# A change to a kernel

A Trainium2 kernel in Tile. Each change is traced through the code before it is run; then its result is given, and at the end why.

## The inputs

From the reference program:

~~~python
D_MODEL = 1024
BATCH = 1
SEQ = 256
DEPTH = 2
DEC_BATCH = 1
DEC_SEQ = 256
PAST_LEN = 128
N_MIXERS = 4
D_FF = 2816
RMS_EPS = 1e-6
CONV_K = 5
SSD_D_INNER = 2 * D_MODEL
SSD_HEAD_DIM = 64
SSD_N_HEADS = SSD_D_INNER // SSD_HEAD_DIM
SSD_N_GROUPS = 8
SSD_D_STATE = 128
SSD_CHUNK = 128
SSD_CONV_DIM = SSD_D_INNER + 2 * SSD_N_GROUPS * SSD_D_STATE
SSD_IN_DIM = SSD_D_INNER + SSD_CONV_DIM + 2 * SSD_N_HEADS
GDN_N_K_HEADS = 8
GDN_N_V_HEADS = 16
GDN_HEAD_K = 128
GDN_HEAD_V = 128
GDN_CHUNK = 64
GDN_QK_DIM = GDN_N_K_HEADS * GDN_HEAD_K
GDN_V_DIM = GDN_N_V_HEADS * GDN_HEAD_V
GDN_CONV_DIM = 2 * GDN_QK_DIM + GDN_V_DIM
GDN_IN_DIM = GDN_CONV_DIM + GDN_V_DIM + 3 * GDN_N_V_HEADS
ATT_N_HEADS = 16
ATT_N_KV_HEADS = 4
ATT_HEAD_DIM = D_MODEL // ATT_N_HEADS
ATT_WINDOW = 128
ATT_QKV_DIM = (ATT_N_HEADS + 2 * ATT_N_KV_HEADS) * ATT_HEAD_DIM
ROPE_THETA = 10000.0
RWKV_HEAD = 64
RWKV_N_HEADS = D_MODEL // RWKV_HEAD
RWKV_DECAY_LORA = 64
RWKV_AAA_LORA = 64
~~~

The reference program's inputs, by name, type and shape:

~~~text
x_prompt: float32 [1, 256, 1024]
x_sample: float32 [1, 256, 1024]
ffn1_norm: float32 [2, 1024]
ffn1_w_gu: float32 [2, 1024, 5632]
ffn1_w_down: float32 [2, 2816, 1024]
mix_norm: float32 [2, 1024]
ffn2_norm: float32 [2, 1024]
ffn2_w_gu: float32 [2, 1024, 5632]
ffn2_w_down: float32 [2, 2816, 1024]
ssd_w_in: float32 [1, 1024, 6208]
ssd_conv_w: float32 [1, 5, 4096]
ssd_conv_b: float32 [1, 4096]
ssd_a_log: float32 [1, 2, 32]
ssd_dt_bias: float32 [1, 2, 32]
ssd_d: float32 [1, 32]
ssd_norm: float32 [1, 2048]
ssd_w_out: float32 [1, 2048, 1024]
gdn_w_in: float32 [1, 1024, 6192]
gdn_conv_w: float32 [1, 5, 4096]
gdn_conv_b: float32 [1, 4096]
gdn_a_log: float32 [1, 2, 16]
gdn_dt_bias: float32 [1, 2, 16]
gdn_norm: float32 [1, 128]
gdn_w_out: float32 [1, 2048, 1024]
att_w_qkv: float32 [0, 1024, 1536]
att_sinks: float32 [0, 16]
att_w_out: float32 [0, 1024, 1024]
rwkv_x_mu: float32 [0, 6, 1024]
rwkv_w_rkv: float32 [0, 3, 1024, 1024]
rwkv_w0: float32 [0, 2, 1024]
rwkv_w1: float32 [0, 2, 1024, 64]
rwkv_w2: float32 [0, 2, 64, 1024]
rwkv_a0: float32 [0, 1024]
rwkv_a1: float32 [0, 1024, 64]
rwkv_a2: float32 [0, 64, 1024]
rwkv_g1: float32 [0, 1024, 128]
rwkv_g2: float32 [0, 128, 1024]
rwkv_k_k: float32 [0, 1024]
rwkv_k_a: float32 [0, 1024]
rwkv_r_k: float32 [0, 1024]
rwkv_lnx_w: float32 [0, 1024]
rwkv_lnx_b: float32 [0, 1024]
rwkv_w_out: float32 [0, 1024, 1024]
final_norm: float32 [1024]
~~~

## The kernel

This version passes the check below. Parts that the changes do not touch are left out, as marked.

~~~python
from contextlib import ExitStack
import numpy as np
import concourse.bass as bass
from concourse import mybir
F32 = mybir.dt.float32
F32R = mybir.dt.float32r
AF = mybir.ActivationFunctionType
ALU = mybir.AluOpType
P = 128
NT = 512
NF = 22
NP = 4
EPS = 1e-6
C_ID, C_ONE, C_TRI, C_OFF, C_I4, C_IND = 0, 128, 256, 640, 896, 928
N_CONST = 932
N_GAIN = 56
def bc(ap, axis, n):
    a = ap.unsqueeze(axis)
    s = list(a.shape)
    s[axis] = n
    return a.to_broadcast(s)
class Trunk:
    def __init__(self, tc, es, I):
        self.tc, self.nc, self.I = tc, tc.nc, I
        nc = self.nc
        pool = lambda name, bufs, **kw: es.enter_context(tc.tile_pool(name=name, bufs=bufs, **kw))
        self.cp = pool("const", 1)
        self.xp = pool("resid", 8)
        self.xnp = pool("xnorm", 8)
        self.wr = pool("wraw", 3)
        self.wh = pool("whi", 3)
        self.wl = pool("wlo", 3)
        self.tmp = pool("tmp", 2)
        self.dram = pool("dram", 1, space=bass.MemoryType.DRAM)
        self.pm = pool("pmm", 3, space=bass.MemoryType.PSUM)
        n = I["par"].shape[1]
        self.par = self.cp.tile([P, n], F32, name="par")
        nc.sync.dma_start(self.par[:, 0:N_GAIN], I["par"][:, 0:N_GAIN])
        self.mhalf = self.cp.tile([P, 1], F32, name="mhalf")
        nc.gpsimd.memset(self.mhalf[:], -0.5)
        self.i4 = None
        self.zero = self.cp.tile([P, 1], F32, name="zero")
        nc.scalar.activation(self.zero[:], self.mhalf[:], AF.Copy, scale=0.0)
    def constants(self):
        nc, I = self.nc, self.I
        self.cst = self.cp.tile([P, N_CONST], F32, name="cst")
        nc.sync.dma_start(self.cst[:, 0:C_TRI], I["cst"][:, 0:C_TRI])
        nc.sync.dma_start(self.par[:, N_GAIN:], I["par"][:, N_GAIN:])
        nc.sync.dma_start(self.cst[:, C_TRI:], I["cst"][:, C_TRI:])
        self.row = self.cp.tile([P, 256], F32, name="row")
        nc.sync.dma_start(self.row[:], I["rows"].to_broadcast([P, 256]))
    def rounded(self):
        if self.i4:
            return
        nc = self.nc
        self.i4 = self.cp.tile([P, 32], F32R, name="i4")
        nc.scalar.activation(self.i4[:], self.c(C_I4, 32), AF.Copy)
    def c(self, at, n):
        return self.cst[:, at:at + n]
    BUFS = dict(acc=1, X=4, rstd=1, qk0=1, zb=4)
    def t(self, name, shape=(P, NT), dtype=F32, pool=None, tag=None):
        tag = tag or name
        return (pool or self.tmp).tile(list(shape), dtype, name=name, tag=tag, bufs=self.BUFS.get(tag, 2))
    def split(self, src, scale, pool, tag, name, bufs=None, into=None):
        nc = self.nc
        if pool is self.xnp:
            both = pool.tile([P, 2 * NT], F32R, name=name, tag=tag)
            into = both[:, 0:NT], both[:, NT:]
        h, l = into or (pool.tile([P, NT], F32R, name=name + n, tag=tag, **({"bufs": bufs} if bufs else {})) for n in "hl")
        if scale is None:
            nc.scalar.activation(h[:], src, AF.Copy)
            nc.vector.tensor_tensor(l[:], src, h[:].bitcast(F32), op=ALU.subtract)
        else:
            self.anchor = nc.scalar.activation(h[:], src, AF.Copy, scale=scale).ins
            nc.vector.scalar_tensor_tensor(l[:], src, scale, h[:].bitcast(F32), op0=ALU.mult, op1=ALU.subtract)
        return h, l
    def sumsq(self, x, t, acc):
        nc = self.nc
        sq = self.t("sq")
        nc.scalar.activation(sq[:], x, AF.Square)
        if t == 0:
            nc.gpsimd.tensor_copy(acc[:], sq[:])
        else:
            nc.gpsimd.tensor_tensor(acc[:], acc[:], sq[:], op=ALU.add)
    def rstd(self, sums, n, tag="rstd", pool=None, between=None):
        nc = self.nc
        ps = pool.tile([P, NT], F32, name="pn", tag="g") if pool else self.pm.tile([P, NT], F32, name="pn", tag="mm")
        for k, sq in enumerate(sums):
            for c in range(4):
                self.last = nc.tensor.matmul(ps[:, c:c + 1], sq[:, c * P:c * P + P], self.c(C_ONE, 1), start=(k, c) == (0, 0),
                                             stop=(k, c) == (len(sums) - 1, 3)).ins
        if between:
            with self.tc.issue_after(self.last):
                between()
        sm = lambda nm: self.tmp.tile([P, 4], F32, name=nm, tag=nm, bufs=1)
# ... lines 96 to 103 left out
        for c in range(4):
            self.last = nc.tensor.matmul(ps[:, c * P:c * P + P], r[:, c:c + 1].to_broadcast([P, P]), self.c(C_ID, P), start=True, stop=True).ins
        if tag is None:
            return ps
        out = self.t(tag)
        nc.scalar.copy(out[:], ps[:])
        return out
    def stats(self, x, tag="rstd", between=None):
        acc = self.t("acc")
        for t in range(7):
            self.sumsq(x[t][:], t, acc)
        sq = self.t("sq")
        self.nc.scalar.activation(sq[:], x[7][:], AF.Square)
        return self.rstd([acc, sq], 1024, tag, between=between)
    def plain(self, x, g):
        return [self.split(x[t][:], self.par[:, g + t:g + t + 1], self.xnp, "xn", f"xn{t}") for t in range(8)]
    def start(self, x, feed, plain, names, **kw):
        g = self.multiply(feed, plain, names[0], **kw)
        for _ in range(3):
            next(g)
        ps = []
        r = self.stats(x, between=lambda: ps.append(self.run(g)))
        with self.tc.issue_after(self.last):
            ps.append(self.run(self.multiply(feed, plain, names[1], **kw)))
        return r, *ps
    def normed(self, x, g, r):
        parts = []
        for t in range(8):
            u = self.t("t")
            (self.nc.gpsimd if t % 3 == 2 else self.nc.vector).tensor_tensor(u[:], x[t][:], r[:], op=ALU.mult)
            parts.append(self.split(u[:], self.par[:, g + t:g + t + 1], self.xnp, "xn", f"xn{t}"))
        return parts
    def halves(self, panels, between=None):
        nc = self.nc
        def loads():
            for src in panels:
                for k1 in range(0, src.shape[1], 8):
                    m = min(8, src.shape[1] - k1)
                    raw = self.wr.tile([P, m, P], F32, tag="w", name="wr")
                    if between and src is panels[0]:
                        nc.sync.dma_start(raw[:, 0:4], src[:, 0:4, :])
                        between(0)
                        nc.sync.dma_start(raw[:, 4:8], src[:, 4:8, :])
                        between(1)
                    else:
                        nc.sync.dma_start(raw[:], src[:, k1:k1 + m, :])
                    for k0 in range(0, m, 4):
                        n = min(4, m - k0)
                        h = self.wh.tile([P, n, P], F32R, tag="w", name="wh")
                        l = self.wl.tile([P, n, P], F32R, tag="w", name="wl")
                        r = raw[:, k0:k0 + n, :]
                        nc.scalar.activation(h[:], r, AF.Copy)
                        nc.vector.tensor_tensor(l[:], r, h[:].bitcast(F32), op=ALU.subtract)
                        yield h, l, n
        def feed(ahead):
            while ahead is not None:
                now, ahead = ahead, next(g, None)
                yield now
        g = loads()
        return feed(next(g))
    def multiply(self, feed, parts, name, K=None, pool=None, tag="mm"):
        p = (pool or self.pm).tile([P, NT], F32, name=name, tag=tag)
        K, k = K or len(parts), 0
        while k < K:
            h, l, n = next(feed)
            for q in range(n):
                a, b = parts[k]
                mm = self.nc.tensor.matmul
                mm(p[:], h[:, q, :], a[:], start=k == 0, stop=False)
                mm(p[:], h[:, q, :], b[:], start=False, stop=False)
                mm(p[:], l[:, q, :], a[:], start=False, stop=k == K - 1)
                k += 1
                yield 0.64
        return p
    def product(self, src, parts, name):
        return self.run(self.multiply(self.halves([src]), parts, name))
    @staticmethod
    def run(g):
        while True:
            try:
                next(g)
            except StopIteration as e:
                return e.value
    @staticmethod
    def weave(*streams):
        live = [[b, g, (e - b) / c] for g, c, b, e in streams]
        while live:
            s = min(live, key=lambda s: s[0])
            try:
                s[0] += next(s[1]) * s[2]
            except StopIteration:
                live.remove(s)
    def ffn(self, x, g, wgu, wd, load=None):
        nc, tc = self.nc, self.tc
        feed = self.halves([wgu[j, :, s] for j in range(NP) for s in range(2)], load)
        parts = self.plain(x, g)
        f32 = lambda a: a.bitcast(F32)
        tt, stt, act = nc.vector.tensor_tensor, nc.vector.scalar_tensor_tensor, nc.scalar.activation
        with tc.tile_pool(name="hid", bufs=10, reuse_waits="tile") as hp:
            hid = []
            with tc.tile_pool(name="form", bufs=6, reuse_waits="tile") as fp, \
                    tc.tile_pool(name="quad", bufs=3, reuse_waits="tile") as qp, \
                    tc.tile_pool(name="pgu", bufs=5, space=bass.MemoryType.PSUM, reuse_waits="tile") as pp:
                for j in range(NP):
                    if j == 0 and not load:
                        rstd, pg, pu = self.start(x, feed, parts, ("pg", "pu"), pool=pp, tag="pa")
                    else:
                        pg = self.run(self.multiply(feed, parts, "pg", pool=pp, tag="pa"))
                        pu = self.run(self.multiply(feed, parts, "pu", pool=pp, tag="pa"))
                    if j == 0 and load:
                        self.constants()
                        rstd = self.stats(x)
                    a = self.t("t")
                    b = self.t("v")
                    tt(a[:], pg[:], rstd[:], op=ALU.mult)
                    act(a[:], a[:], AF.Silu)
                    stt(b[:], pu[:], -1.0, rstd[:], op0=ALU.mult, op1=ALU.mult)
                    tt(b[:], b[:], a[:], op=ALU.mult)
                    h = hp.tile([P, 2, NT], F32R, name=f"h{j}", tag="p", bufs=NP)
                    self.split(b[:], None, None, None, None, into=(h[:, 0], h[:, 1]))
                    hid.append((h[:, 0], h[:, 1]))
                    if j == 0:
                        forms = self.forms(x, g, rstd, hp, fp)
                        next(forms)
                F = [None] * 7
                prep = self.quads(wgu, qp)
                ahead = next(prep)
                held = []
                for q in range((NF - NP) // 2):
                    sb = lambda n, tag: self.t(n, (P, 2, 256), tag=tag)
                    v = hp.tile([P, 2, 2, 256], F32, name="hq", tag="h")
                    for n in range(7):
                        if F[n] is None:
                            F[n] = next(forms)
                        (h, l), ahead = ahead, next(prep, None)
                        p, (fh, fl) = pp.tile([P, 2, 256], F32, name=f"p{n}", tag="pa"), F[n]
                        for e in range(2):
                            for k in range(4):
                                mm = nc.tensor.matmul
                                mm(p[:, e], h[:, e, k, :], fh[:, k, :], start=(e, k) == (0, 0), stop=False)
                                mm(p[:, e], h[:, e, k, :], fl[:, k, :], start=False, stop=False)
                                mm(p[:, e], l[:, e, k, :], fh[:, k, :], start=False, stop=(e, k) == (1, 3))
                        if n == 0:
                            a = sb("a", "t")
                            act(a[:], p[:], AF.Copy)
                        elif n == 1:
                            p7 = p
                        elif n == 2:
                            tt(v[:, 1], p[:], a[:], op=ALU.add)
                            tt(v[:, 0], p7[:], v[:, 1], op=ALU.add)
                        elif n == 3:
                            tt(a[:], p[:], a[:], op=ALU.add)
                            g1 = sb("g1", "sq")
                            act(g1[:], a[:], AF.Silu)
                        elif n == 4:
                            b = sb("b", "v")
                            tt(b[:], p[:], v[:, 1], op=ALU.add)
                            tt(v[:, 1], p[:], v[:, 0], op=ALU.add)
                        elif n == 5:
                            tt(v[:, 0], p[:], v[:, 0], op=ALU.add)
                            tt(v[:, 0], v[:, 0], g1[:], op=ALU.mult)
                        else:
                            tt(b[:], p[:], b[:], op=ALU.add)
                            g2 = sb("g2", "sq")
                            act(g2[:], b[:], AF.Silu)
                            tt(v[:, 1], v[:, 1], g2[:], op=ALU.mult)
                    held.append(v)
            with tc.tile_pool(name="hhi", bufs=len(held), reuse_waits="tile") as hh:
                for v in held:
                    h, l = (pool.tile([P, 2, 2, 256], F32R, name="hh", tag="h") for pool in (hh, hp))
                    act(h[:], v[:], AF.Copy)
                    tt(l[:], v[:], f32(h[:]), op=ALU.subtract)
                    hid += [(h[:, :, e, :], l[:, :, e, :]) for e in range(2)]
                cut = (0, 8, 16, NF)
                feed = self.halves([wd[m][:, a:b, :] for a, b in zip(cut, cut[1:]) for m in range(2)] + [wd[m] for m in range(2, 8)])
                first = [self.multiply(feed, hid, "pd") for _ in range(2)]
                for a, b in zip(cut, cut[1:3]):
                    for f in first:
                        for _ in range(a, b):
                            next(f)
                for m in range(8):
                    p = self.run(first[m] if m < 2 else self.multiply(feed, hid, "pd"))
                    stt(x[m][:], p[:], -0.5, x[m][:], op0=ALU.mult, op1=ALU.add)
    def forms(self, x, g, r, hp, fp):
        nc = self.nc
        tt, stt = nc.vector.tensor_tensor, nc.vector.scalar_tensor_tensor
        b11, b12, b21, b22, t1, t2, t3 = (hp.tile([P, 4, 256], F32, name=n, tag="h")[:] for n in
                                          ("b11", "b12", "b21", "b22", "t1", "t2", "t3"))
        for n in range(2):
            for t in range(8):
                s = slice(256 * n, 256 * n + 256)
                stt((b11, b12, b21, b22)[2 * (t // 4) + n][:, t % 4, :], x[t][:, s], self.par[:, g + t:g + t + 1], r[:, s],
                    op0=ALU.mult, op1=ALU.mult)
        def parts(src, n):
            pool, tag = (fp, "f") if n < 3 else (self.xnp, "xn")
            h, l = (pool.tile([P, 4, 256], F32R, name=f"f{n}{c}", tag=tag) for c in "hl")
            nc.scalar.activation(h[:], src, AF.Copy)
            tt(l[:], src, h[:].bitcast(F32), op=ALU.subtract)
            return h, l
        f0 = parts(b11, 0)
        tt(t3, b22, b12, op=ALU.subtract)
        f1 = parts(t3, 1)
        tt(t1, b11, b12, op=ALU.subtract)
        stt(t2, t1, -1.0, b22, op0=ALU.mult, op1=ALU.subtract)
        f2 = parts(t2, 2)
        yield
        yield f0
        yield f1
        yield f2
        yield parts(b21, 3)
        yield parts(t1, 4)
        stt(t2, t2, -1.0, b21, op0=ALU.mult, op1=ALU.subtract)
        yield parts(t2, 5)
        yield parts(b22, 6)
    def quads(self, wgu, qp):
        nc = self.nc
        tt = nc.vector.tensor_tensor
        def load(j, s, k, pool, tag):
            raw = pool.tile([P, 2, 4 * P], F32, name="wq", tag=tag)
            nc.sync.dma_start(raw[:], wgu[j:j + 2, :, s, k:k + 4, :].rearrange("j p k c -> p j (k c)"))
            return raw[:]
        def parts(src):
            h, l = (qp.tile([P, 2, 4, P], F32R, name="q" + c, tag="q" + c) for c in "hl")
            v = src.rearrange("p e (k c) -> p e k c", k=4)
            nc.scalar.activation(h[:], v, AF.Copy)
            tt(l[:], v, h[:].bitcast(F32), op=ALU.subtract)
            return h, l
        for j in range(NP, NF, 2):
            g1 = load(j, 0, 0, self.wr, "w")
            u1 = load(j, 1, 0, qp, "qa")
            u2 = load(j, 1, 4, self.wr, "w")
            s1, s2 = (qp.tile([P, 2, 4 * P], F32, name=n, tag="qs", bufs=2)[:] for n in ("s1", "s2"))
            yield parts(g1)
            tt(s1, u1, u2, op=ALU.add)
            tt(u1, u1, g1, op=ALU.add)
            yield parts(u1)
            tt(s2, s1, g1, op=ALU.add)
            yield parts(s2)
            g2 = load(j, 0, 4, qp, "qa")
            yield parts(g2)
            yield parts(s1)
            yield parts(u2)
            tt(s2, s2, g2, op=ALU.add)
            yield parts(s2)
    def conv_silu(self, p, cw, cb, ct, out):
        nc = self.nc
        a = self.t("v")
        u3 = p[:].rearrange("p (q l) -> p q l", q=2)
        a3 = a[:].rearrange("p (q l) -> p q l", q=2)
        w = lambda k: cw[:, ct * 5 + k:ct * 5 + k + 1]
        nc.scalar.activation(a[:], p[:], AF.Identity, scale=w(2), bias=cb[:, ct:ct + 1])
        for k in (0, 1, 3, 4):
            s = k - 2
            lo, hi = max(0, -s), 256 - max(0, s)
            nc.vector.scalar_tensor_tensor(a3[:, :, lo:hi], u3[:, :, lo + s:hi + s], w(k), a3[:, :, lo:hi],
                                           op0=ALU.mult, op1=ALU.add)
        u = self.t("t")
        nc.scalar.activation(u[:], a[:], AF.Tanh)
        out = a[:] if out is None else out
        nc.vector.scalar_tensor_tensor(out, u[:], 1.0, a[:], op0=ALU.add, op1=ALU.mult)
        return out
    def halve(self, at, n, name):
        t = self.cp.tile([P, n], F32, name=name)
        self.nc.vector.tensor_scalar_mul(t[:], self.par[:, at:at + n], 0.5)
        return t
    def softplus(self, out, v, alloc):
        nc = self.nc
        e, d, s2, q = (alloc(n) for n in ("spe", "spd", "sps", "spq"))
        nc.scalar.activation(e[:], v, AF.Abs)
        nc.scalar.activation(e[:], e[:], AF.Exp, scale=-1.0)
        E = nc.gpsimd
        line = lambda o, i, a, b: E.tensor_scalar(o[:], i[:], a, b, op0=ALU.mult, op1=ALU.add)
# ... lines 376 to 387 left out
    def steps(self, p, r, n, nh, bias, al, wk, pp, sp):
        nc = self.nc
        raw = wk.tile([P, NT], F32, name="raw", tag=self.rtag, bufs=self.BUFS.get(self.rtag, 2))
        nc.vector.tensor_tensor(raw[0:n, :], p[0:n, :], r[0:n, :], op=ALU.mult)
        pt = pp.tile([P, 4, P], F32, name="pt", tag="t", bufs=self.tb)
# ... lines 393 to 403 left out
        ea = self.dp.tile([P, 64], F32, name="ea", tag="ea")
        with self.tc.issue_after(self.anchor):
            nc.scalar.activation(ea[:], al, AF.Exp)
        nc.vector.tensor_scalar(ea[:], ea[:], -1.0, None, op0=ALU.mult)
        nc.vector.tensor_tensor(use(g[:]), dt[:], row(ea[:]), op=ALU.mult)
        return dt, g, pt
    def cumsums(self, g, fac, wk, pp, edges=True):
        nc = self.nc
        pc = pp.tile([P, NT], F32, name="pc", tag="t", bufs=self.tb)
# ... lines 413 to 416 left out
        G = wk.tile([64, NT], F32, name="G", tag=self.rtag, bufs=self.BUFS.get(self.rtag, 2))
        nc.scalar.copy(G[:], pc[0:64, :])
        self.gs = []
        self.gd = self.dram.tile([2, 64, 4, P], F32, name="gd")
        if edges:
            ge = self.dp.tile([P, 2, 2, P], F32R, name="ge", tag="ge")
            with self.tc.issue_after(self.anchor):
                nc.scalar.activation(ge[:], bc(bc(self.zero[:], 1, 2), 1, 2).to_broadcast([P, 2, 2, P]), AF.Copy)
        for d in range(2):
            Gd = G[32 * d:32 * d + 32, :]
            t = self.dp.tile([72, NT], F32R, name=f"gs{d}", tag=f"gs{d}")
            nc.scalar.activation(t[0:32, :], Gd, AF.Copy)
            nc.vector.tensor_tensor(t[32:64, :], Gd, t[0:32, :].bitcast(F32), op=ALU.subtract)
            with self.tc.issue_after(self.anchor):
                nc.scalar.activation(t[64:72, :].rearrange("p (c l) -> p c l", c=4), bc(self.cst[64:72, C_IND:C_IND + 4], 2, P), AF.Copy)
            nc.sync.dma_start(self.gd[d].rearrange("r c s -> r (c s)"), t[0:64, :].bitcast(F32))
            for e in range(2 if edges else 0):
                src = t[32 * e:32 * e + 32, :].bitcast(F32).rearrange("p (q c l) -> p q c l", q=2, c=2)[:, :, 1 - d, :]
                nc.scalar.activation(ge[64 * e + 32 * d:64 * e + 32 * d + 32, :, 1 - d, :], src, AF.Copy)
            self.gs.append(t)
        self.ge = ge if edges else None
        pw = pp.tile([P, 2, 2, 32], F32, name="pw", tag="t", bufs=self.tb)
        w = self.dp.tile([P, 2, 2, 32], F32, name="Wtok", tag="Wtok")
        at = lambda a, d: a[:].rearrange("p (q c) h -> p q c h", q=2)[:, :, d, 32 * d:32 * d + 32]
# ... lines 441 to 450 left out
    def pairs(self, i, wk):
        R = self.t("Lr", (72, 2, 2, P), tag="sq")
        nc = self.nc
        nc.sync.dma_start(R[0:64], bc(self.I["hot"][:, 2 * i:2 * i + 2, :], 1, 2))
        for d in range(2):
            for e in range(2):
                r = 32 * e + 2 * i
                nc.sync.dma_start(R[64 + 4 * e:68 + 4 * e, d], self.gd[d, r:r + 2].rearrange("r c s -> c r s"))
        L = wk.tile([72, 2, 2, P], F32R, name="L", tag="L", bufs=self.lb)
        nc.scalar.activation(L[:], R[:], AF.Copy)
        return L
    def decay(self, L, v, E, pp):
        nc = self.nc
        ps = []
        for d in range(2):
            p = pp.tile([P, NT], F32, name="pg", tag="g")
            nc.tensor.matmul(p[:], L[:, d, v, :], self.gs[d][:], start=True, stop=True)
            ps.append(p)
        e = E[:].rearrange("p c l -> p (c l)")
        nc.scalar.copy(e, ps[0][:])
        nc.vector.tensor_tensor(e, e, ps[1][:], op=ALU.min)
        nc.scalar.activation(e, e, AF.Exp)
    def border(self, h, out, pp):
        p = pp.tile([P, NT], F32, name="pe", tag="g")
        self.nc.tensor.matmul(p[:], self.i4[:, h:h + 1].to_broadcast([P, P]), self.ge[:].rearrange("p q c l -> p (q c l)"),
                              start=True, stop=True)
        self.nc.scalar.activation(out, p[:], AF.Exp)
    def ssd(self, x, o):
        self.rounded()
        nc, tc, I = self.nc, self.tc, self.I
# ... lines 481 to 487 left out
        with tc.tile_pool(name="y", bufs=16, reuse_waits="tile") as yp:
            ys = [None] * 16
            with tc.tile_pool(name="dec", bufs=1, reuse_waits="tile") as self.dp, \
                    tc.tile_pool(name="work", bufs=2, reuse_waits="tile") as wk, \
                    tc.tile_pool(name="ps", bufs=2, space=bass.MemoryType.PSUM, reuse_waits="tile") as pp:
                bs, cs, xs, cc, ls, zs = {}, {}, {}, {}, {}, {}
                def conv(kind, n, p, r=None):
                    ct = {"B": 16, "C": 24, "X": 0}[kind] + n
                    out = self.t(kind, pool=wk)
                    if r:
                        nc.vector.tensor_tensor(out[:], p[:], r[:], op=ALU.mult)
                        p = out
                    self.conv_silu(p, cw, cb, ct, out[:])
                    {"B": bs, "C": cs, "X": xs}[kind][n] = out
                def gate(_, t, p, r=None):
                    zs[t] = self.t("zb", pool=wk)
                    if r:
                        nc.vector.tensor_tensor(zs[t][:], p[:], r[:], op=ALU.mult)
                        p = zs[t]
                    self.silu2(zs[t][:], p)
                    if ys[t] is not None:
                        gated(t)
                def gated(t):
                    nc.gpsimd.tensor_tensor(ys[t][:], ys[t][:], zs[t][:], op=ALU.mult)
                    self.sumsq(ys[t][:], t, acc)
# ... lines 513 to 516 left out
                def dense(js):
                    for k, n in js:
                        p = yield from self.multiply(feed, parts, "p" + k)
                        if k == "z":
                            gate(k, n, p)
                        else:
                            conv(k, n, p)
# ... lines 524 to 528 left out
                sp = lambda nm, shape=[P, 4, 64]: self.dp.tile(shape, F32, name=nm, tag=nm)
# ... lines 530 to 534 left out
                def products(g):
                    cc[g] = CF, CB, CO = [self.t(n, (P, 2, 2, P), pool=wk) for n in ("CF", "CB", "CO")]
                    B, C = bs.pop(g), cs.pop(g)
                    for a in range(2):
                        pc = pp.tile([P, 2, 256], F32, name="pcb", tag="t", bufs=self.tb)
# ... lines 540 to 544 left out
                        nc.vector.tensor_tensor(CB[:, :, a, :], dg, bc(tri(1), 1, 2), op=ALU.mult)
                        nc.scalar.copy(CO[:, :, 1 - a, :], pc[:, :, (1 - a) * P:(2 - a) * P])
                        yield 0.85
                def scan(ti):
                    CF, CB, CO = cc[ti // 2]
                    X = xs.pop(ti)
                    L = ls.pop(ti)
                    pt = pp.tile([P, 4, P], F32, name="pxt", tag="t", bufs=self.tb)
                    for c in range(4):
                        nc.tensor.transpose(pt[:, c, :], X[:, c * P:c * P + P], self.c(C_ID, P))
                    XT = self.t("XT", (P, 4, P), pool=wk)
                    nc.scalar.copy(XT[:], pt[:])
                    XW = self.t("XW", (P, 4, P), pool=wk)
                    for hh in range(2):
# ... lines 559 to 563 left out
                    for hh in range(2):
# ... lines 565 to 569 left out
                        E = self.t("E", (P, 4, P), pool=wk)
# ... lines 571 to 574 left out
                        for c in range(4):
                            nc.scalar.activation(m2[:, c, :], flat(CB)[:, c, :], AF.Copy, scale=dtt[:, c, 32 + h:33 + h])
                        nc.gpsimd.tensor_tensor(m[:], m[:], m2[:], op=ALU.add)
                        nc.vector.tensor_tensor(m[:], m[:], E[:], op=ALU.mult)
# ... lines 579 to 584 left out
                    py = pp.tile([P, 4, P], F32, name="py", tag="y", bufs=1)
# ... lines 586 to 591 left out
                    Y = yp.tile([P, NT], F32, name=f"y{ti}", tag="y")
# ... lines 593 to 598 left out
                def part(t):
                    pool, tag = (self.xnp, "xn") if t < 8 else (wk, ("B", "C", "CF", "X")[t - 8]) if t < 12 else (yp, "y")
                    yz.append(self.split(ys[t][:], self.par[:, o["ssd_norm"] + t:o["ssd_norm"] + t + 1], pool, tag, f"yz{t}",
                                         self.BUFS.get(tag, 2) if pool is wk else None))
# ... lines 603 to 606 left out
                def last(js):
                    yield from dense(js)
                    for t in range(14):
                        part(t)
                        yield 0.0
                    for a, b in zip(cut, cut[1:3]):
                        for m in range(NS):
                            if a == 0:
                                started.append(self.multiply(outs, yz, "po", 16, *((None, "mm") if m < 3 else (pp, "g"))))
                            for k in range(a, b):
                                yield next(started[m])
                self.run(dense(rounds[0]))
                for i in range(8):
                    js = rounds[i + 1]
                    self.weave((dense(js), 5.2 * len(js), 0.0, 1.0) if i < 7 else (last(js), 5.2 * len(js) + 9 * NS, 0.0, 1.0),
                               (products(i), 1.7, 0.1, 0.15),
                               *((scan(2 * i + v), 5.4, 0.1 + 0.4 * v, 0.1 + 0.4 * v + 0.45) for v in range(2)))
                for t in (14, 15):
                    part(t)
                r2 = self.rstd([acc], 2048, "rstd", pp)
                for m in range(8):
                    p = self.run(started[m] if m < NS else self.multiply(outs, yz, "po"))
                    a = self.t("t")
                    nc.vector.tensor_tensor(a[:], p[:], r2[:], op=ALU.mult)
                    (nc.vector if m > 5 else nc.gpsimd).tensor_tensor(x[m][:], x[m][:], a[:], op=ALU.add)
    def silu2(self, out, p):
        nc = self.nc
        a = self.t("t")
        nc.scalar.activation(a[:], p[:], AF.Tanh, scale=0.5)
        nc.vector.scalar_tensor_tensor(out, a[:], 1.0, p[:], op0=ALU.add, op1=ALU.mult)
    def gdn(self, x, o):
        nc, tc, I = self.nc, self.tc, self.I
        self.tb, self.rtag, self.lb = 3, "qk0", 1
        plain = self.plain(x, o["mix_norm"] + 8)
        cw = self.halve(o["gdn_cw"], 160, "cw")
        cb = self.halve(o["gdn_cb"], 32, "cb")
        gh = self.halve(o["gdn_norm"], 1, "gh")
        W = lambda t: I["gdn_w"][t]
        park, opark, zpark = (self.dram.tile([n, P, NT], F32, name=nm) for n, nm in ((8, "park"), (16, "opark"), (16, "zpark")))
        alt = lambda s: bc(self.c(C_TRI + 128 * s, 256), 1, 2)
        half = lambda a: a[:].rearrange("p (q c) l -> p q (c l)", q=2)
        flat = lambda a: a[:].rearrange("p c l -> p (c l)")
        with tc.tile_pool(name="dec", bufs=1, reuse_waits="tile") as self.dp, \
                tc.tile_pool(name="work", bufs=2, reuse_waits="tile") as wk, \
                tc.tile_pool(name="ps", bufs=2, space=bass.MemoryType.PSUM, reuse_waits="tile") as pp:
            T4 = lambda name, bufs=1, dtype=F32, tag=None: wk.tile([P, 4, P], dtype, name=name, tag=tag or name, bufs=bufs)
            VV = lambda name: T4(name, 5, tag="vv")
            PT = lambda name, shape=(P, 4, P): pp.tile(list(shape), F32, name=name, tag="t", bufs=self.tb)
            sm = lambda name, shape, bufs=2: wk.tile([P] + shape, F32, name=name, tag=name, bufs=bufs)
            ks, qs, sy, cu, vt, os_ = {}, {}, {}, {}, {}, {}
            edge = [self.dp.tile([P, 4, P], F32, name=f"edge{hh}", tag=f"edge{hh}") for hh in range(2)]
            for e in edge:
                nc.gpsimd.memset(e[:], 0.0)
            self.full = [self.dram.tile([2, 8, P + 1, P], F32, name=n)[:] for n in ("dt", "dtt")]
            for f in self.full:
                for n in range(4):
                    nc.sync.dma_start(f[n // 2, 4 * (n % 2):4 * (n % 2) + 4, 0:P].rearrange("m s c -> s m c"), edge[n % 2][:])
            def systems(i):
                kT = ks[i]
                pt = PT("pkt")
                for c in range(4):
                    nc.tensor.transpose(pt[:, c, :], kT[:, c * P:c * P + P], self.c(C_ID, P))
                kt = T4("ktok", 3)
                nc.scalar.copy(kt[:], pt[:])
                n, r, a, s2 = sm("kn", [4]), sm("kr", [4]), sm("ka", [4]), sm("ks", [4], 3)
                dump = self.t("sq")
                for c in range(4):
                    nc.scalar.activation(dump[:, 0:P], kt[:, c, :], AF.Square, accum_out=n[:, c:c + 1])
                nc.vector.tensor_scalar(n[:], n[:], EPS, None, op0=ALU.add)
                nc.gpsimd.tensor_tensor(r[:], n[:], self.mhalf[:].to_broadcast([P, 4]), op=ALU.pow)
                nc.vector.tensor_tensor(a[:], r[:], r[:], op=ALU.mult)
                nc.vector.tensor_tensor(a[:], a[:], n[:], op=ALU.mult)
                nc.vector.tensor_scalar(a[:], a[:], -0.5, 1.5, op0=ALU.mult, op1=ALU.add)
                nc.vector.tensor_tensor(r[:], r[:], a[:], op=ALU.mult)
                nc.vector.tensor_tensor(s2[:], r[:], n[:], op=ALU.mult)
                nc.vector.tensor_tensor(r[:], r[:], r[:], op=ALU.mult)
                bk = sm("bk", [4, 2], 3)
                nc.vector.tensor_tensor(bk[:], beta[:, :, 2 * i:2 * i + 2], bc(r[:], 2, 2), op=ALU.mult)
                bw = sm("bw", [4, 2], 3)
                nc.vector.tensor_tensor(bw[:], bk[:], wend[:, :, :, 2 * i:2 * i + 2].rearrange("p q d v -> p (q d) v"), op=ALU.mult)
                N = wk.tile([P, 8, P], F32, name="N", tag="N", bufs=2)
                Es = []
                sy[i] = N, Es, kt, s2, bk, bw
                L = self.pairs(i, wk)
                yield 0.43
                for v in range(2):
                    E = self.xp.tile([P, 4, P], F32, name="E", tag="x")
                    self.decay(L, v, E, pp)
                    Es.append(E)
                    yield 0.43
                pk = PT("pkk")
                for c in range(4):
                    nc.tensor.matmul(pk[:, c, :], kT[:, c * P:c * P + P], kT[:, c * P:c * P + P], start=True, stop=True)
                for v in range(2):
                    for c in range(4):
                        nc.vector.scalar_tensor_tensor(N[:, 4 * v + c, :], pk[:, c, :], bk[:, c, v:v + 1], Es[v][:, c, :],
                                                       op0=ALU.mult, op1=ALU.mult)
                yield 0.87
                cu[i] = self.bases(N, wk)
            def scores(i):
                pq = PT("pqk")
                for c in range(4):
                    nc.tensor.matmul(pq[:, c, :], ks[i][:, c * P:c * P + P], qs[i][0][:, c * P:c * P + P], start=True, stop=True)
                qk = [T4("qk0"), T4("qk1")]
                for s in range(2):
                    nc.vector.tensor_tensor(half(qk[s]), half(pq), alt(s), op=ALU.mult)
                return qk
            def chain(i, v, qk):
# ... lines 715 to 717 left out
                U = lambda s, c: u4[:, c % 2 if s else 1 - c % 2, c, :]
                def K(s):
                    k = T4("K", 4, tag="mk")
                    nc.vector.tensor_tensor(k[:], qk[s][:], E[:], op=ALU.mult)
                    return k
# ... lines 723 to 727 left out
                for c in range(4):
                    nc.scalar.activation(vd[:, c, :], p1[:, c, :], AF.Copy, scale=bw[:, c, v:v + 1])
                v1 = VV("v1")
                nc.vector.tensor_tensor(v1[:], p1[:], bb, op=ALU.mult)
# ... lines 732 to 735 left out
                S = T4("S", 2)
                nc.scalar.copy(S[:], pS[:])
                yield 0.87
                p2 = PT("p2")
# ... lines 740 to 745 left out
                O = T4("o", 5)
                for c in range(4):
                    nc.scalar.activation(O[:, c, :], p4[:, c, :], AF.Copy, scale=egt[:, c, h:h + 1])
                for c in range(4):
                    nc.vector.scalar_tensor_tensor(rh[:, c, :], p2[:, c, :], egt[:, c, h:h + 1], V[:, c, :], op0=ALU.mult, op1=ALU.subtract)
# ... lines 751 to 772 left out
            def norms(i):
                r = self.inv_rows(os_[i][2], wk)
                yield 1.74
                for v in range(2):
                    O, h = os_[i][v], 2 * i + v
                    Z = self.t("zb", tag="v")
                    nc.sync.dma_start(Z[:], zpark[h])
                    for c in range(4):
                        nc.scalar.activation(O[:, c, :], O[:, c, :], AF.Copy, scale=r[:, c, v:v + 1])
                    yield 0.43
                    pt = PT("pot")
# ... lines 784 to 791 left out
            def normal(p, into):
                nc.vector.tensor_tensor(into[:], p[:], r[:], op=ALU.mult)
                return into
            def key(i, p):
                ks[i] = f = wk.tile([P, NT], F32, name="kq", tag="kq", bufs=6)
                self.conv_silu(normal(p, f), cw, cb, 8 + i, f[:])
            def query(i, p):
                f = wk.tile([P, NT], F32, name="kq", tag="kq", bufs=6)
                self.conv_silu(normal(p, f), cw, cb, i, f[:])
                sq = self.t("sq")
                nc.scalar.activation(sq[:], f[:], AF.Square)
                def late():
                    pn = pp.tile([P, 4, 2], F32, name="pss", tag="g")
                    self.colsums(pn, 0, sq)
                    qe = sm("qe", [4], 3)
                    nc.vector.tensor_scalar(qe[:], pn[:, :, 0], 128.0 * EPS, 128.0 * EPS * EPS, op0=ALU.mult, op1=ALU.add)
                    qs[i] = f, qe
                return late
            def value(h, p):
                vf = self.conv_silu(normal(p, self.t("vq", tag="t")), cw, cb, 16 + h, None)
                def late():
                    pt = p[:].rearrange("p (c l) -> p c l", c=4)
                    for c in range(4):
                        nc.tensor.transpose(pt[:, c, :], vf[:, c * P:c * P + P], self.c(C_ID, P))
                    V = self.xp.tile([P, 4, P], F32, name="vt", tag="x")
                    for c in range(4):
                        nc.scalar.activation(V[:, c, :], pt[:, c, :], AF.Copy, scale=sy[h // 2][3][:, c:c + 1])
                    vt.setdefault(h // 2, []).append(V)
                return late
            def zgate(h, p):
                a, z = self.t("t"), normal(p, self.t("v"))
                nc.scalar.activation(a[:], z[:], AF.Tanh, scale=0.5)
                nc.vector.scalar_tensor_tensor(z[:], a[:], 1.0, z[:], op0=ALU.add, op1=ALU.mult)
                nc.sync.dma_start(zpark[h], z[:])
# ... lines 826 to 832 left out
            def prepare(t, O=None):
                if O is None:
                    O = self.t("ob", tag="t")[:]
                    nc.sync.dma_start(O, opark[t])
                pool, tag, bufs = ((self.xnp, "xn", None) if t < 8 else (wk, ("CT", "CU")[t // 10], (3, 4)[t // 10]) if t < 12 else
                                   (wk, "kq", 6) if t < 13 else (self.xp, "x", None) if t < 14 else (wk, ("mk", "vv")[t - 14], (4, 5)[t - 14]))
                if 8 <= t < 12:
                    wide = pool.tile([P, 1024], F32R, name=f"oz{t}", tag=tag, bufs=bufs)
                    gated[t] = self.split(O, gh[:], None, None, None, into=[wide[:, n:n + NT] for n in (0, NT)])
                else:
                    gated[t] = self.split(O, gh[:], pool, tag, f"oz{t}", bufs)
            wo = I["gdn_out"]
            NS = 5
# ... lines 846 to 848 left out
            def begin():
                for t in range(8, 12):
                    prepare(t)
                    yield 0.0
                for a, b in zip(cut, cut[1:3]):
                    for m in range(NS):
                        if a == 0:
                            started.append(self.multiply(outs, gated, "po", 16, *((None, "mm") if m < 3 else (pp, "g"))))
                        for k in range(a, b):
                            yield next(started[m])
            def dense(js):
                late = None
                for j in js:
                    g, n = self.multiply(feed, plain, "p" + j[0]), 0
                    while True:
# ... lines 864 to 868 left out
                        n += 1
                        if n == 2 and late:
                            late()
                            late = None
# ... lines 873 to 881 left out
            sp = lambda nm, shape=[P, 4, 64]: wk.tile([P, 4, 64], F32, name=nm, tag="bs", bufs=5) if len(shape) == 3 else wk.tile(shape, F32, name=nm, tag="sp" + nm, bufs=1)
            _, gtok, pt = self.steps(p, r, 96, 16, self.row[:, 128:192], self.row[:, 192:256], wk, pp, sp)
            beta = self.dp.tile([P, 4, 16], F32, name="beta", tag="beta")
            nc.scalar.activation(beta[:], pt[:, :, 64:80], AF.Exp, scale=-1.0)
            nc.vector.tensor_scalar(beta[:], beta[:], 1.0, None, op0=ALU.add)
            nc.vector.reciprocal(beta[:], beta[:])
            wend = self.cumsums(gtok, None, wk, pp, False)
            egt = self.dp.tile([P, 4, 16], F32, name="egt", tag="egt")
# ... lines 890 to 914 left out
            for m in range(8):
# ... lines 916 to 918 left out
                x[m] = self.xp.tile([P, NT], F32, name=f"xg{m}", tag="x")
                nc.vector.tensor_tensor(x[m][:], p[:], back[:], op=ALU.add)
    def colsums(self, ps, n, sq):
        for c in range(4):
            self.nc.tensor.matmul(ps[:, c, n:n + 1], sq[:, c * P:c * P + P], self.c(C_ONE, 1), start=True, stop=True)
    def inv_rows(self, v, wk):
        nc = self.nc
        r, a = (wk.tile([P, 4, 2], F32, name=n, tag=n, bufs=1) for n in ("nr", "na"))
        nc.gpsimd.tensor_tensor(r[:], v[:], self.mhalf[:].to_broadcast([P, 8]).rearrange("p (c n) -> p c n", n=2), op=ALU.pow)
        nc.vector.tensor_tensor(a[:], r[:], r[:], op=ALU.mult)
        nc.vector.tensor_tensor(a[:], a[:], v[:], op=ALU.mult)
        nc.vector.tensor_scalar(a[:], a[:], -0.5, 1.5, op0=ALU.mult, op1=ALU.add)
        nc.vector.tensor_tensor(r[:], r[:], a[:], op=ALU.mult)
        return r
    def bases(self, N, wk):
        nc = self.nc
        d1 = self.dram.tile([8, P + 1, P], F32, name="d1", tag="d1", bufs=2)
        nc.sync.dma_start(d1[:, 0:P].rearrange("m s c -> s m c"), N[:])
        B = lambda n, dt=F32: wk.tile([P, 16, 16], dt, name=n, tag="bs", bufs=5)
        R, L, T = B("R"), B("L"), B("T")
        W = wk.tile([P, 512], F32, name="Wp", tag="Wp", bufs=1)
        A = wk.tile([P, 64], F32, name="A", tag="A", bufs=1)
        for d in range(2):
            nc.sync.dma_start((R, L)[d][64 * d:64 * d + 64], self.diagonal(d1[:], 64))
        nc.vector.tensor_copy(L[0:64], R[0:64].rearrange("p j i -> p i j"))
        nc.gpsimd.memset(T[:], 0.0)
        nc.gpsimd.memset(T[:].rearrange("p i c -> p (i c)")[:, ::17], 1.0)
        def at(t, n, *ap):
            a = t[:]
            return bass.AP(tensor=a.tensor, offset=a.offset + n, ap=[a.ap[0], *([s, c] for s, c in ap if c > 1 or s == 1)])
        def times(out, a, b, dims, negate):
            w = at(W, 0, *((int(np.prod(dims[n + 1:])), d) for n, d in enumerate(dims)))
            nc.vector.tensor_tensor(w, a, b, op=ALU.mult)
            nc.vector.tensor_reduce(out, w, axis=mybir.AxisListType.X, op=ALU.add, negate=negate)
        for i in range(1, 4):
            times(at(T, 16 * i, (68, 4), (1, i)), at(L, 16 * i, (68, 4), (0, i), (1, i)), at(T, 0, (68, 4), (1, i), (16, i)),
                  (4, i, i), True)
        for b in (4, 8):
            for s in range(0, 16, 2 * b):
                n = 17 * s
                times(at(A, 0, (b, b), (1, b)), at(L, n + 16 * b, (16, b), (0, b), (1, b)), at(T, n, (0, b), (1, b), (16, b)),
                      (b, b, b), False)
                times(at(T, n + 16 * b, (16, b), (1, b)), at(T, n + 17 * b, (16, b), (0, b), (1, b)), at(A, 0, (0, b), (1, b), (b, b)),
                      (b, b, b), True)
        TT = B("TT")
        nc.vector.tensor_copy(TT[:], T[:].rearrange("p i c -> p c i"))
        for n, t in enumerate((T, TT)):
            nc.sync.dma_start(self.diagonal(self.full[n], 128), t[:])
        out = [[], []]
        for hh in range(2):
            for n, nm in enumerate(("CT", "CU")):
                dst = wk.tile([P, 1024], F32, name=nm, tag=nm, bufs=3 + n)
                for f in range(2):
                    nc.sync.dma_start(dst[:, 512 * f:512 * f + 512].rearrange("s (m c) -> s m c", m=4),
                                      self.full[f][n ^ f, 4 * hh:4 * hh + 4, 0:P].rearrange("m s c -> s m c"))
                out[hh].append(dst)
        return out
    @staticmethod
    def diagonal(a, n):
        return bass.AP(tensor=a.tensor, offset=a.offset, ap=[[16 * P + 16, n], [P, 16], [1, 16]])
    @staticmethod
    def blocks(t, b):
        a = t[:]
        return bass.AP(tensor=a.tensor, offset=a.offset, ap=[a.ap[0], [2 * b, 256 // b], [512 + b, 2], [1, b]])
    def doubling(self, N, CT, CU, wk, PT, hh, edge):
        nc = self.nc
        for n, b in enumerate((16, 32, 64)):
            X, U = self.blocks(CT, b), self.blocks(CU, b)
            one = lambda a, c: a[:, c * (64 // b):(c + 1) * (64 // b)]
            as_ = lambda a: a.rearrange("p (n s e) -> p n s e", s=2, e=b)
            all_ = lambda a: a.rearrange("p c (n s e) -> p (c n) s e", s=2, e=b)
            if b < 64:
                UX = wk.tile([P, 4, P], F32, name="UX", tag="ux", bufs=2)
                nc.scalar.copy(all_(UX[:]), U)
            yield 0.0
            pM = PT("pM")
            for c in range(4):
                nc.tensor.matmul(as_(pM[:, c, :]), N[:, 4 * hh + c, :], one(X, c), start=True, stop=True)
            if b < 64:
                M1 = wk.tile([P, 4, P], F32, name="M1", tag="lv", bufs=3)
                nc.vector.scalar_tensor_tensor(M1[:], pM[:], -1.0, bc(self.c(C_OFF + 128 * n, P), 1, 4), op0=ALU.mult, op1=ALU.mult)
            else:
                M1 = edge
                for r, l in ((slice(0, 64), slice(64, 128)), (slice(64, 128), slice(0, 64))):
                    nc.scalar.activation(M1[r, :, l], pM[r, :, l], AF.Copy, scale=-1.0)
            yield 0.87
            if b < 64:
                pT = PT("pT")
                for c in range(4):
                    nc.tensor.matmul(pT[:, c, :], UX[:, c, :], M1[:, c, :], start=True, stop=True)
                nc.vector.tensor_tensor(X, X, all_(pT[:]), op=ALU.add)
            pU = PT("pU")
            for c in range(4):
                nc.tensor.matmul(as_(pU[:, c, :]), M1[:, c, :], one(U, c), start=True, stop=True)
            nc.vector.tensor_tensor(U, U, all_(pU[:]), op=ALU.add)
            yield 1.74
    def final(self, x, g, y):
        nc = self.nc
        r = self.stats(x, None)
        for t in range(8):
            nc.vector.scalar_tensor_tensor(x[t][:], x[t][:], self.par[:, g + t:g + t + 1], r[:], op0=ALU.mult, op1=ALU.mult)
            nc.sync.dma_start(y[t], x[t][:])
PHASES = ("f1a", "ssd", "f2a", "f1b", "gdn", "f2b", "final")
def trunk_kernel(tc, I, y, o, phases=PHASES):
    with ExitStack() as es:
        k = Trunk(tc, es, I)
        x = [k.xp.tile([P, NT], F32, name=f"x{t}", tag="x") for t in range(8)]
        def load(half):
            for t in range(4 * half, 4 * half + 4):
                k.nc.sync.dma_start(x[t][:], I["x"][t])
        if phases[0][0] != "f" or phases[0] == "final":
            load(0)
            load(1)
            k.constants()
            load = None
        for ph in phases:
            if ph[0] == "f" and ph != "final":
                s, i = ph[:2], "ab".index(ph[2])
                k.ffn(x, o[s + "_norm"] + 8 * i, I[f"{s}_gu"][i], I[f"{s}_wd"][i], load)
                load = None
            elif ph == "ssd":
                k.ssd(x, o)
            elif ph == "gdn":
                k.gdn(x, o)
            else:
                k.final(x, o["final_norm"], y)
        if "final" not in phases:
            for t in range(8):
                k.nc.sync.dma_start(y[t], x[t][:])
def constants():
    c = np.zeros((P, N_CONST), np.float32)
    i, j = np.arange(P)[:, None], np.arange(P)[None, :]
    c[:, C_ID:C_ID + P] = i == j
    c[:, C_ONE:C_ONE + P] = 1
    for n, m in enumerate((j >= i, j <= i, j >= i)):
        c[:, C_TRI + P * n:C_TRI + P * n + P] = m
    for n, b in enumerate((16, 32)):
        c[:, C_OFF + P * n:C_OFF + P * n + P] = (i // (2 * b) == j // (2 * b)) & (i // b != j // b)
    c[:, C_I4:C_I4 + 32] = i % 32 == j[:, :32]
    c[64:72, C_IND:C_IND + 4] = -1.0 * (i[:8] % 4 == j[:8, :4])
    return c
# ... lines 1060 to 1078 left out
    def add(name, a):
        a = np.asarray(a, np.float32)
        o[name] = sum(c.shape[1] for c in cols)
        cols.append(np.concatenate([a, np.zeros((P - a.shape[0], a.shape[1]), np.float32)]) if a.shape[0] < P else a)
# ... lines 1083 to 1098 left out
def kernel(**inputs):
    import concourse.bacc as bacc
    import concourse.tile as tile
    from concourse.bass_utils import run_bass_kernel_spmd
    arrays, o = layout(inputs)
    nc = bacc.Bacc("TRN2", target_bir_lowering=False, num_devices=1, dynamic_dma_scratch_size=1024)
    I = {k: nc.dram_tensor("in_" + k, a.shape, F32, kind="ExternalInput").ap() for k, a in arrays.items()}
    y = nc.dram_tensor("out_y", (8, P, NT), F32, kind="ExternalOutput").ap()
    with tile.TileContext(nc, schedule_with_timeline_sim=True) as tc:
        trunk_kernel(tc, I, y, o)
    r = run_bass_kernel_spmd(nc, [{"in_" + k: a for k, a in arrays.items()}], core_ids=[0])
# ... lines 1110 to 1112 left out
~~~

## The check

Each version is built for the chip and then run in the instruction-level simulator with its race detector on. The run must end, and the outputs must be finite and agree with the reference within bounds. A version can fail by a data race, a semaphore race, a deadlock, NaN or inf, wrong values, a read of memory that it has not written, or a refusal by the build. The simulator fills memory that was never written with NaN and refuses most reads of bytes that still belong to an earlier tile. Tile gives a tile its slot at its first write; tiles of one tag take their slots in the order in which the code first writes them, while other ready work may be reordered; a deadlock over slots is found when the kernel is built.

## Change 1, to the kernel above

~~~diff
--- before.py
+++ after.py
@@ -193,8 +193,11 @@
                 s[0] += next(s[1]) * s[2]
             except StopIteration:
                 live.remove(s)
+    @staticmethod
+    def plain_pairs(first):
+        return NP if first else NP - 2
     def ffn(self, x, g, wgu, wd, load=None):
-        nc, tc = self.nc, self.tc
+        nc, tc, NP = self.nc, self.tc, self.plain_pairs(load)
         feed = self.halves([wgu[j, :, s] for j in range(NP) for s in range(2)], load)
         parts = self.plain(x, g)
         f32 = lambda a: a.bitcast(F32)
@@ -226,7 +229,7 @@
                         forms = self.forms(x, g, rstd, hp, fp)
                         next(forms)
                 F = [None] * 7
-                prep = self.quads(wgu, qp)
+                prep = self.quads(wgu, qp, NP)
                 ahead = next(prep)
                 held = []
                 for q in range((NF - NP) // 2):
@@ -315,7 +318,7 @@
         stt(t2, t2, -1.0, b21, op0=ALU.mult, op1=ALU.subtract)
         yield parts(t2, 5)
         yield parts(b22, 6)
-    def quads(self, wgu, qp):
+    def quads(self, wgu, qp, NP):
         nc = self.nc
         tt = nc.vector.tensor_tensor
         def load(j, s, k, pool, tag):
~~~

### Trace

1. The diff by hunk.
 - New static `plain_pairs(first)`: returns 4 when `first` is truthy, else 2. In `ffn` a local `NP` now replaces the module constant. It sets the `halves` panel list, tag "p" (`bufs=NP`), the `range(NP)` loop and the count of `q` rounds.
 - `self.quads(wgu, qp, NP)`: passes that local on.
 - `def quads(self, wgu, qp, NP)`: its `range(NP, NF, 2)` uses the parameter, so it touches `wq` loads on tags "w" and "qa" and the `q` tiles.

2. Which calls change? `trunk_kernel` passes `load` to the first phase "f1a" and then sets `load = None`. So f1a has NP = 4 as before, while f2a, f1b and f2b have NP = 2. `plain_pairs` reads the module's NP = 4, giving 4 - 2 = 2. The local name is bound before its first use in `ffn`, and the tuple's right side reads only `self`, so there is no unbound name.

3. Does the panel feed still match its consumers? With NP = 2 the panels are j = 0, 1 by s = 0, 1, four in all. `start` consumes two at j = 0, and `pg` and `pu` at j = 1 consume the other two. Each panel yields two groups of four k-blocks and `multiply` takes 8. The feed ends exactly.

4. Do the quad generator and its consumer agree? `range(2, 22, 2)` gives ten pairs with seven yields each, 70 in total. The loop runs `(NF - NP) // 2` = 10 rounds of seven. At the first trip `j:j + 2` is 2:4, in the middle 12:14, at the last 20:22; all lie in 22 blocks. The packing code in `layout` is partly left out, so it is not judged.
 The printed algebra uses the same `wgu[j, :, s]` layout for plain panels and quads. The plain path negates u through `-1.0`; `s2 = s1 + g1` and `u1 + g1` fit a second block row of -u. No printed line ties a block's form to j >= 4.

5. Does `hid` still have 22 entries? Two plain ones plus 10 x 2 make 22. `cut = (0, 8, 16, NF)` and the `wd` panels therefore fit. Each index keeps its own d_ff block: entries 0 and 1, then 2 to 21.

6. Space: a tag "p" tile is 2 x 512 x 4 = 4096 bytes; it falls from four slots to two. Pool `hhi`, with `bufs=len(held)`, rises from nine slots of 4096 bytes to ten. The net is 4096 bytes less in that phase. PSUM tags are unchanged.

7. Does tag "h" of pool `hid` still suffice? The pool has `bufs=10`, and NP does not enter that number. Its users, in order of first write, are seven tiles in `forms` (b11 to t3), then one `hq` per round, then one low-part tile per held `v`.
 In round q = 0 the last form, `parts(b22, 6)`, is produced, so all seven form tiles can be released afterwards.
 With NP = 4: the nine `hq` tiles occupy nine slots, and one of ten is free for the first low part.
 With NP = 2: hq 0, 1 and 2 take the three slots left beside the forms; hq 3 to 9 take the seven released ones. After round 9 all ten slots hold live `v` tiles.

8. Can any of those ten be released before the first low part is written? The tiles are kept by `held.append(v)`, and each is read last in the closing loop:
 `h, l = (pool.tile(... tag="h") for pool in (hh, hp))`
 `act(h[:], v[:], AF.Copy)`
 `tt(l[:], v[:], f32(h[:]), op=ALU.subtract)`
 On trip 0 the copy lands in `hhi` slot 0. The `tt` is the first write of `l`, so it needs an `hp` "h" slot. It also reads v0, so v0 is released only after this same `tt`. v1 to v9 each await their own later `tt`, whose `l` is first written after l0's.
 No accessor remaining can free a slot before trip 0's `tt`. That instruction waits for its own completion.

9. Did this work before? With nine held, l0 takes the tenth slot, its `tt` frees v0, l1 takes that slot, and so on to l8. The chain rests on that single spare slot, which the tenth round consumes. f1a still has it.

10. The remaining place: tag "p" with `bufs=2` holds h0 and h1, both live to the end of `ffn`. Two tiles meet two slots, so it closes.

11. Weighing: feed counts, indices, space and `hid` order close. The slot cycle in f2a is independent of scheduling, since ten live tiles fill ten slots and the eleventh tile's writer is a reader of one of them. Slots are allotted while the kernel is built, so this should stop the build as a deadlock before any value is computed.

Verdict before the run: it deadlocks (chance of passing: 3 in 100).

### Result

The version deadlocked.

~~~text
DeadlockException: Deadlock detected!
Tile wh_10698 (needed by I-10700, InstActivation from kernel.py::155) is waiting for a slot of tag 'w' of pool 'whi' (bufs=3); all of that tag's slots are held by wh_10658, wh_10663, wh_10681.
Tile wr_10782 (needed by I-10783, InstDMACopy from kernel.py::149) is waiting for a slot of tag 'w' of pool 'wraw' (bufs=3); all of that tag's slots are held by wr_10679, wr_10714, wr_10748.
Tile hh_10617 (needed by I-10619, InstTensorTensor from kernel.py::278) is waiting for a slot of tag 'h' of pool 'hid' (bufs=10); all of that tag's slots are held by hq_10154, hq_10388, hq_8265, hq_8516, hq_8750, hq_8984, hq_9218, hq_9452, hq_9686, hq_9920.
If the tiles on a line above must be live at the same time, raise bufs= for their tag or give some of them another tag.
  line 1110, in kernel: with tile.TileContext(nc, schedule_with_timeline_sim=True) as tc:
~~~

## Trying a fix

Steps 7 and 8 found this: `hh_10617`, the low part at line 278, waits for tag 'h' of pool 'hid' (bufs=10), held by ten `hq` tiles. The `wh` and `wr` waits follow from it. A repair can supply one slot beyond the held tiles: `(NF - NP) // 2 + 1`.

~~~diff
--- before.py
+++ after.py
@@ -203,5 +203,5 @@
         f32 = lambda a: a.bitcast(F32)
         tt, stt, act = nc.vector.tensor_tensor, nc.vector.scalar_tensor_tensor, nc.scalar.activation
-        with tc.tile_pool(name="hid", bufs=10, reuse_waits="tile") as hp:
+        with tc.tile_pool(name="hid", bufs=(NF - NP) // 2 + 1, reuse_waits="tile") as hp:
             hid = []
             with tc.tile_pool(name="form", bufs=6, reuse_waits="tile") as fp, \
~~~

The count stays 10 in f1a and becomes 11 in the other three, so the first low part has a free slot and each subtraction frees the next. With tag "p" at two slots and `hhi` at ten, the closing phase needs 2 + 11 + 10 = 23 slots of 4096 bytes, as 4 + 10 + 9 did. The risk left is the values of blocks 2 and 3, whose packing is partly left out; the printed signs of both paths agree. Chance of passing: 91 in 100.

The patched version passed the check.

The run confirms that eleven slots close the chain in `f2a`, `f1b` and `f2b`, and that blocks 2 and 3 give values within bounds as quads, which rested on left-out packing; it was not run on a chip. The patch cures the fault, keeps the whole change and adds no ordering. It gives up the 4096 bytes per partition saved in the closing phase. No other printed place needs the same mend.

## Why change 1 failed

The rule comes from the language of the kernel: a tile gets its slot at its first write, and a slot returns only after its tile's last accessor. An instruction that first writes one tile and is the last reader of another of the same tag therefore needs a slot beyond those held. Before the change nine held tiles in ten slots left that spare, and `f1a` still had it.

On a chip. The build stops while the instructions are being ordered, so no program exists and nothing reaches a chip.

The trace in hindsight. The forecast was right, by the right cause. Steps 7 and 8 decided it, and step 9 gives the contrast correctly: 9 held tiles plus 1 spare.

Recounted: (22 - 2) / 2 = 10 rounds, 10 x 7 = 70 yields, 2 + 20 = 22 entries of `hid`, and 8192 bytes less against 4096 more in step 6. All agree. One wording in step 2 is false, without effect on the forecast: the tuple's right side reads the parameter `load` as well as `self`.

Step 4 left the packing in `layout` unjudged. The patched version passed with blocks 2 and 3 taken as quads, so their values are within bounds. Step 11 names `f2a`; the message does not name the phase, but `f2a` is the first phase with ten held tiles.

To carry over. When a change alters how many tiles a loop keeps live, compare that count with the `bufs` of their tag, and check that a slot is still spare if the instruction that frees a held tile is also the first writer of a new tile of the same tag.
